# A change to a kernel

A Trainium2 kernel in raw Bass. Each change is traced through the code before it is run; then its result is given, and at the end why.

## The inputs

From the reference program:

~~~python
D_MODEL = 1024
BATCH = 1
SEQ = 256
DEPTH = 1
NSA_WIDTH = D_MODEL // 2
POOL_WIDTH = D_MODEL // 4
SGU_WIDTH = D_MODEL // 4
MIX_WIDTH = NSA_WIDTH + POOL_WIDTH + SGU_WIDTH
NSA_HEADS = 8
NSA_KV_GROUPS = 2
HEADS_PER_GROUP = NSA_HEADS // NSA_KV_GROUPS
HEAD_DIM = NSA_WIDTH // NSA_HEADS
KV_WIDTH = NSA_KV_GROUPS * HEAD_DIM
GATE_WIDTH = NSA_HEADS * 3
CMP_STRIDE = 16
CMP_LEN = 2 * CMP_STRIDE
CMP_HIDDEN = 2 * HEAD_DIM
SEL_BLOCK = 64
SEL_TOPK = 16
N_LOCAL_SEL = 2
SEL_RATIO = SEL_BLOCK // CMP_STRIDE
SEL_AGG = (1.0, 2.0, 2.0, 2.0, 1.0)
FORCE_SCORE = 1e9
WINDOW = 512
Q_BLOCK = 128
REL_BUCKETS = 32
REL_MAX_DIST = 1024
POOL_WINDOWS = (2, 4, 8, 16)
POOL_GROUPS = len(POOL_WINDOWS)
POOL_CH = POOL_WIDTH // POOL_GROUPS
SGU_GROUPS = 4
SGU_CH = SGU_WIDTH // SGU_GROUPS
SGU_CHUNK = 128
IN_WIDTHS = (NSA_WIDTH, KV_WIDTH, KV_WIDTH, KV_WIDTH, KV_WIDTH, KV_WIDTH, KV_WIDTH,
             GATE_WIDTH, POOL_WIDTH, SGU_WIDTH, SGU_WIDTH)
MEM_LEN = 256
def setup_inputs(seed=0):
    out = dict(first_inputs(seed))
    for name, value in second_inputs(seed + 1).items():
        if name != "x":
            out[name + "_2"] = value
    return out
def setup_inputs(seed=0):
    import zlib
    import numpy as np
    out = dict(_drawn_inputs(seed))
    spreads = {}
    factors = {'cmp_b1': 8.0,
     'cmp_b2': 8.0,
     'sgu_norm_b': 8.0,
     'conv_b': 6.864,
     'mlstm_head_norm_w_2': 7.432}
    for name, (base, spread) in spreads.items():
        noise = np.random.default_rng([zlib.crc32(name.encode()), seed]).standard_normal(out[name].shape)
        drawn = base * np.exp(spread * noise) if base else spread * noise
        out[name] = __import__('jax').numpy.asarray(drawn.astype(out[name].dtype))
    for name, factor in factors.items():
        out[name] = (out[name] * factor).astype(out[name].dtype)
    return out
~~~

## The kernel

This version passes the check below. Parts that the changes do not touch are left out, as marked.

~~~python
from contextlib import ExitStack
import concourse.bass as bass
from concourse import mybir
F32 = mybir.dt.float32
F32R = mybir.dt.float32r
ALU = mybir.AluOpType
ACT = mybir.ActivationFunctionType
AX = mybir.AxisListType
P = 128
S = 256
META = 16
T = META + S
D = 1024
KT = D // P
HEADS, GROUPS, HD = 8, 2, 64
# ... lines 16 to 19 left out
E_TILES = 16
# ... lines 21 to 28 left out
SLOTS = 4
# ... lines 30 to 34 left out
CHUNK = {}
NCHUNKS = 0
for _name, _n in _LAYOUT:
    CHUNK[_name] = NCHUNKS
    NCHUNKS += _n
_TILES = dict(sgu_v=1, cmp=1, vsw=1, sgu_mix=1, pool_mix=2, mv=2, mv2=2, down=8, conv_out=8, lout=2, oz=8)
TILE = {}
_t = 0
for _name, _n in _LAYOUT:
    TILE[_name] = _t
# ... lines 45 to 56 left out
NORM_X, NORM_MEM, NORM_MIX, NORM_X1, NORM_MEMOUT, NORM_X2, NORM_FFN, NORM_H0, NORM_H1, NORM_FINAL = range(10)
# ... lines 58 to 61 left out
ACT_CONV = ACT_FFN + FFN_TILES
ACT_LSTM = ACT_CONV + E_TILES
SQ_H1, SQ_FINAL = 32, 40
EARLY = 3
# ... lines 66 to 75 left out
class Chain:
    def __init__(self, eng, sem):
        self.eng, self.sem, self.count = eng, sem, 0
        self.earlier = 0
    def begin_round(self, i, notes):
        self.earlier, self.body_end = notes * i, self.count + notes
    def end_rounds(self, rounds, notes):
        assert self.count == self.body_end
        self.earlier, self.count = 0, self.count + notes * (rounds - 1)
    def note(self, ins):
        ins.then_inc(self.sem, 1)
        self.count += 1
        return ins
    def wait(self):
        self.eng.wait_ge(self.sem, self.count + self.earlier)
# ... lines 91 to 93 left out
def build(nc, weights, x_in, mem_in, meta_in, params, final_gain, rel_bias, onehot, out, bias_rows):
    with ExitStack() as ctx:
# ... lines 96 to 102 left out
        w_hi = sb("w_hi", [P, SLOTS, D], F32R)
        w_lo = sb("w_lo", [P, SLOTS, D], F32R)
# ... lines 105 to 124 left out
        small = sb("small", [P, 160])
        AR = sb("AR", [P, 12200])
        def col(name, i=0, w=1):
            return cst[:, COL[name] + i:COL[name] + i + w]
        def ar(off, *dims):
            n = 1
            for d in dims:
                n *= d
            v = AR[:, off:off + n]
            if len(dims) == 1:
                return v
            if len(dims) == 2:
                return v.rearrange("p (a b) -> p a b", a=dims[0])
            if len(dims) == 3:
                return v.rearrange("p (a b c) -> p a b c", a=dims[0], b=dims[1])
            return v.rearrange("p (a b c d) -> p a b c d", a=dims[0], b=dims[1], c=dims[2])
# ... lines 141 to 161 left out
        KTm = ar(8448, KT, S)
# ... lines 163 to 166 left out
        mv = ar(11532, 2, 2)
        rs2 = ar(11536, 2)
# ... lines 169 to 175 stand in the diff
        final_row = ar(3584, D)
        scaled = ar(0, 2, 512)
# ... lines 178 to 181 left out
        vg = sqv[:, 512:1024].rearrange("p (a b) -> p a b", a=2)
# ... lines 183 to 210 left out
        def v_meta(h, rows=slice(0, META_ROWS)):
# ... lines 212 to 240 left out
        SC = psum("scores", 1024)
# ... lines 242 to 257 left out
        hi_ready, lo_ready, chunk_done = sem("hi_ready"), sem("lo_ready"), sem("chunk_done")
# ... lines 259 to 270 left out
        act_ready, act_hi, act_lo = sem("act_ready"), sem("act_hi"), sem("act_lo")
# ... lines 272 to 277 left out
        pool_padded, pool_diff, pool_mixed = sem("pool_padded"), sem("pool_diff"), sem("pool_mixed")
        sgu_gated, mix_hi, mix_lo, kc_zero = sem("sgu_gated"), sem("mix_hi"), sem("mix_lo"), sem("kc_zero")
# ... lines 280 to 282 left out
        scores, max_ready, exped, probs, turned, copied, outs = (
            sem("scores"), sem("max_ready"), sem("exped"), sem("probs"), sem("turned"), sem("copied"), sem("outs"))
# ... lines 285 to 297 left out
        row_loaded, half_done, half_squared, half_based, final_root, final_rstd, final_ready = (
            sem("row_loaded"), sem("half_done"), sem("half_squared"), sem("half_based"), sem("final_root"), sem("final_rstd"),
            [sem("final_ready0"), sem("final_ready1")])
        vec_steps, act_steps, pool_steps = sem("vec_steps"), sem("act_steps"), sem("pool_steps")
        def acc(t):
# ... lines 303 to 308 stand in the diff
            return wide_acc("up", r, S)
        def conv_acc(r):
            return wide_acc("conv_in", r, T)
        def wait_evacuated(eng, t, i=0):
            eng.wait_ge(evacuated[t % 2], t // 2 + 1 + 2 * i)
        def wait_chunk(eng, n, i=0):
            eng.wait_ge(chunk_done, n + 1 + 4 * i)
        def freed(ins, t):
            ins.then_inc(evacuated[t % 2], 1)
        def wait_y(eng, update):
            eng.wait_ge(y_ready, 7 * update + 7)
            wait_evacuated(eng, TILE[("w_out", "mo", "down")[update]] + KT - 1)
# ... lines 321 to 323 left out
        def a_hi(k, w=S):
            return AH[:, tile_cols(k, w)]
        def a_lo(k, w=S):
            return AL[:, tile_cols(k, w)]
        def wait_rstd(eng, e):
            eng.wait_ge(rstd_ready, (NORM_X, NORM_X1, NORM_X2, NORM_H0, NORM_H1).index(e) + 1)
# ... lines 330 to 347 left out
        def _(sp):
            def load(n, i=0):
                if n >= SLOTS:
                    sp.wait_ge(lo_ready, n - SLOTS + 1 + 4 * i)
# ... lines 352 to 368 left out
            first = SLOTS + 2
# ... lines 370 to 380 left out
        def _(pool):
            chain = Chain(pool, pool_steps)
            def sum_squares(ready, lo):
                ready(0)
                for m in range(1, KT - 1):
                    ready(m)
                    ins = nc.gpsimd.tensor_tensor(SS[:, lo:T], SQ[:, 0, lo:T] if m == 1 else SS[:, lo:T], SQ[:, m, lo:T], ALU.add)
# ... lines 388 to 456 left out
        def _(act):
# ... lines 458 to 463 left out
            def ahead(n, i=0):
                if n + AHEAD < NCHUNKS:
                    hi(n + AHEAD, i)
# ... lines 467 to 537 left out
            def swap(j, name):
                wait_evacuated(act, TILE[name])
                for a, b in ((0, HD), (HD, 0)):
                    nc.scalar.activation(kS[a:a + HD, j, :], kT[b:b + HD, j, :], ACT.Copy).then_inc(swapped, 1)
# ... lines 542 to 550 left out
            nc.scalar.activation(rstd_m[:, 0:S], spread_mem(), ACT.Copy).then_inc(mem_rstd, 1)
            act.wait_ge(cmp_hidden, 1)
            nc.scalar.activation(hk, OB[1][:, 0:32], ACT.Gelu_apprx_tanh, bias=col("cmp_b1", 0)).then_inc(cmp_copied, 1)
            act.wait_ge(hc_zero, 1)
            for r in range(4):
                nc.scalar.activation(hc[:, :, r, 0:NCMP], OB[0][:, 0:32].rearrange("p (g c) -> p g c", g=2)[:, :, 0:NCMP],
                                     ACT.Gelu_apprx_tanh, bias=col("cmp_b1", 1)).then_inc(cmp_copied, 1)
# ... lines 558 to 563 left out
            nc.scalar.activation(gT[0:24, :], gT[0:24, :], ACT.Exp, scale=-1.0).then_inc(gate_exp, 1)
            def out_hi(j):
                act.wait_ge(outs, j + 1)
                nc.scalar.activation(a_hi(j), OB[j % 2][:, 0:S], ACT.Copy).then_inc(act_hi, 1)
            def fill_act(h):
                if h == 0:
# ... lines 570 to 575 left out
                    freed(last, t)
                    act.wait_ge(cp_turned, 1)
                    nc.scalar.activation(PcT[:, :, :], OB[0][:, 0:512].rearrange("p (g t) -> p g t", g=2),
                                         ACT.Copy).then_inc(cp_copied, 1)
                if h == GELU_HEAD:
                    wait_evacuated(act, TILE["sgu_v"])
                    chain.wait()
                    nc.scalar.activation(vg[:, :, :], vg[:, :, :], ACT.Gelu_apprx_tanh).then_inc(sgu_gelu, 1)
# ... lines 584 to 589 stand in the diff
                    ahead(n)
                act.wait_ge(max_ready, h + 1)
# ... lines 592 to 597 left out
                chain.wait()
# ... lines 599 to 606 left out
                if h < HEADS - 1:
                    ahead(n + 1)
                if h >= 2 and h % 2 == 0:
                    out_hi(h // 2 - 1)
# ... lines 611 to 627 stand in the diff
                ahead(n)
                to_y(t, m, "g_mix_post", n, out_acc(m))
            def v_act(name, q):
# ... lines 631 to 633 left out
                freed(nc.scalar.activation(VM[:, 2 * h:2 * h + 2, :, :].rearrange("p r b c -> p b r c"),
                                           acc(t)[:, :].rearrange("p (b r c) -> p b r c", b=2, r=2), ACT.Copy), t)
# ... lines 636 to 659 left out
            def m_copy(h):
# ... lines 661 to 663 left out
                nc.scalar.activation(PTm[:, h % 2, :, :], PTB[:, (h % 2) * 512:(h % 2) * 512 + 512].rearrange("p (m t) -> p m t", m=2),
                                     ACT.Copy).then_inc(m_copied, 1)
            def m_hi(h):
                act.wait_ge(m_outs, h + 1)
                nc.scalar.activation(AH[:, EDGE + 2 * h * S:EDGE + (2 * h + 2) * S], OB[h % 2][:, :], ACT.Copy).then_inc(act_hi, 1)
# ... lines 669 to 696 left out
            ahead(CHUNK["up"] + 1)
            take_root(NORM_X2, S, loaded=True)
            ahead(CHUNK["up"] + 2)
            keep_rstd(NORM_X2, S)
            nc.scalar.activation(small[:, 157:158], eps_col, ACT.Gelu_apprx_tanh)
            taps = col("ffn_conv", 0, 176).rearrange("p (a b) -> p a b", b=8)
# ... lines 703 to 709 stand in the diff
                                         scale=taps[:, span(p + 2 * i, 1), 4 * v + 2]).then_inc(f_init, 1)
                    if hidden is not None:
                        (ffn_gelu, ffn_hidden)[v](p - 1, i, hidden)
# ... lines 713 to 715 left out
            def ffn_hidden(p, i, dst):
                act.wait_ge(act_ready, p + 1 + 2 * i)
                nc.scalar.activation(dst, Ft[:, p % 2, :], ACT.Copy).then_inc(act_hi, 1)
# ... lines 719 to 734 left out
            ahead(CHUNK["conv_in"])
            act.wait_ge(meta_loaded, 16)
            to_hi_and_square(0, 2, "g_conv")
# ... lines 738 to 756 stand in the diff
                ahead(n)
                ahead(n + 1)
                wait_evacuated(act, t)
                nc.scalar.activation(XH[:, m, EDGE:EDGE + T], XR[:, m, :], ACT.Copy, scale=col("g_mlstm", m)).then_inc(raw_hi, 1)
# ... lines 761 to 768 left out
            for m in range(KT):
                ahead(CHUNK["lq"] + m)
                if m == 0:
                    wait_evacuated(act, TILE["lgates"])
                    nc.scalar.activation(gx[0:36, :], gx[0:36, :], ACT.Identity, bias=col("gate_b")[0:36]).then_inc(g_raw, 1)
# ... lines 774 to 777 left out
            def decay(h):
# ... lines 779 to 784 left out
                rows = SC[:, 640:640 + S]
                nc.scalar.activation(Dl[0:META_ROWS, L_META], rows[0:META_ROWS, :], ACT.Exp,
                                     bias=acol[0:META_ROWS, 2, h:h + 1]).then_inc(l_decay, 1)
                nc.scalar.activation(Dl[:, L_FIRST], rows, ACT.Exp, bias=acol[:, 0, h:h + 1]).then_inc(l_decay, 1)
                nc.scalar.activation(Dl[:, L_SECOND], rows[:, P:S], ACT.Exp, bias=acol[:, 1, h:h + 1]).then_inc(l_decay, 1)
            def probs_hi(h):
# ... lines 791 to 793 left out
                nc.scalar.activation(PH[0:META_ROWS, L_META], PF[0:META_ROWS, L_META], ACT.Copy).then_inc(l_phi, 1)
                nc.scalar.activation(PH[:, S:L_PARTS], PF[:, S:L_PARTS], ACT.Copy).then_inc(l_phi, 1)
# ... lines 796 to 826 left out
            def l_hi(h):
                for v in range(4):
                    act.wait_ge(l_turned, 2 * h + v // 2 + 1)
                    nc.scalar.activation(l_out(AH, 4 * h + v), SC[:, v * S:(v + 1) * S], ACT.Copy,
                                         scale=col("head_norm", 4 * h + v)).then_inc(act_hi, 1)
            for h in range(LHEADS):
# ... lines 833 to 840 left out
                for half, q in ((1, 1), (1, 0), (0, 1), (0, 0)):
                    if half == 0:
                        act.wait_ge(l_den, h + 1)
                    nc.scalar.activation(so[:, q, half * S:(half + 1) * S], num_acc(q, half)[:, 0:S], ACT.Square,
                                         accum_out=ssq[:, 2 * half + q:2 * half + q + 1]).then_inc(l_squared, 1)
# ... lines 846 to 848 left out
                nc.scalar.activation(lroot, msq, ACT.Sqrt, bias=eps_col, scale=1.0 / 512).then_inc(l_root, 1)
# ... lines 850 to 863 left out
            def square_half(i):
                if i % 2 == 0:
                    act.wait_ge(half_done, i // 2 + 1)
                else:
                    wait_chunk(act, CHUNK["lout"] + 8 * (i // 2) + 7)
# ... lines 869 to 878 left out
            for b in range(2):
                chain.link(square_half(2 + b))
# ... lines 881 to 887 stand in the diff
        def _(pe):
            def sum_strips(src, w, start, stop, bank=OB[1]):
                w //= STRIPS
                for r in range(STRIPS):
                    last = nc.tensor.matmul(bank[r * STRIP:(r + 1) * STRIP, 0:w], ones_d[:, 0:STRIP], src[:, r * w:(r + 1) * w],
# ... lines 893 to 902 left out
            def stat_x(e, count, w):
                for k in range(KT):
                    if k % 2 == 0:
                        pe.wait_ge(sq_ready, KT * count + k + 2)
                    last = sum_strips(SQ[:, k, T - w:T], w, k == 0, k == KT - 1)
                last.then_inc(stat_ready, 1)
            def stat_sum(e, count, last_ready, w):
                pe.wait_ge(sum_ready, count)
# ... lines 911 to 913 left out
            def stat_y(e, count):
# ... lines 915 to 919 left out
                pe.wait_ge(sum_ready, count)
                add_tokens(SS, True, False)
                pe.wait_ge(last_sq, count)
# ... lines 923 to 932 left out
            def begin(n, t, first, i=0, depth=2):
                pe.wait_ge(lo_ready, n + 1 + 4 * i)
                if first and t >= depth:
                    pe.wait_ge(evacuated[t % 2], t // 2 - depth // 2 + 1 + 2 * i)
            def three(o, n, j, h, l, start, stop):
                s = n % SLOTS
                wh, wl = w_hi[:, s, j * P:(j + 1) * P], w_lo[:, s, j * P:(j + 1) * P]
                nc.tensor.matmul(o, wh, h, start=start, stop=False)
                nc.tensor.matmul(o, wh, l, start=False, stop=False)
                return nc.tensor.matmul(o, wl, h, start=False, stop=stop)
            def side_by_side(count, n, t, o, xh, xl, u):
                for c in range(count):
                    begin(n + c, t + c, True, depth=2 if c < 2 else 4)
                for first in range(0, KT, 2):
# ... lines 947 to 953 left out
                    for k in (first, first + 1):
                        cols = slice(k * P, (k + 1) * P)
                        pe.wait_ge(raw_lo, 8 * u + k + 1)
                        for c in range(count):
                            last = nc.tensor.matmul(o(c), w_hi[:, (n + c) % SLOTS, cols], xl(k), start=False, stop=(k == KT - 1))
                            if k == KT - 1:
                                last.then_inc(chunk_done, 1)
            def chunk(n, t, xh, xl, w, i=0, k0=0, nk=KT, total=KT, ready=None, order=None, between=None, o=None, depth=2):
                begin(n, t, k0 == 0, i, depth)
                o = acc(t)[:, 0:w] if o is None else o
                order = order or range(k0, k0 + nk)
                for k in order:
                    j = k - k0
                    if between and j == KT // 2:
                        between()
                    if ready:
# ... lines 970 to 979 stand in the diff
                    if second and b == 1:
                        second()
                    for k in range(KT):
                        if between and b == 0 and k == KT // 2:
# ... lines 984 to 991 stand in the diff
                return XH[:, k, EDGE:EDGE + T - META]
            def xl(k):
                return XL[:, k, EDGE:EDGE + T - META]
# ... lines 995 to 1007 left out
            def spread_x():
                pe.wait_ge(inverted, NORM_X + 1)
                for r in range(STRIPS):
                    nc.tensor.matmul(OB[0][r % 2 * 64:r % 2 * 64 + 64, S + r // 2:S + r // 2 + 1], root[:, 0:S // STRIPS],
# ... lines 1012 to 1019 stand in the diff
            chunk(CHUNK["kw"], TILE["kw"], xh, xl, S, depth=4)
            chunk(*query(0), xh, xl, S, depth=4)
            pe.wait_ge(mem_sq, 1)
            for k in range(KT):
                last = sum_strips(KTm[:, k, :], S, k == 0, k == KT - 1, PTB)
            last.then_inc(stat_ready, 1)
            pe.wait_ge(cmp_in, 1)
            for c in range(2):
# ... lines 1028 to 1030 left out
                for k in range(KT):
                    j, cols = KT * c + k, slice(k * P, (k + 1) * P)
                    rows = slice(2048 + 64 * j, 2048 + 64 * (j + 1))
# ... lines 1034 to 1036 left out
                last.then_inc(chunk_done, 2)
# ... lines 1038 to 1090 left out
            def qk(h):
# ... lines 1092 to 1100 left out
                for b in range(2):
                    for c in range(2):
                        rows = slice(c * HD, (c + 1) * HD)
# ... lines 1104 to 1119 left out
            def pv(h):
# ... lines 1121 to 1125 left out
                if r == 0 and j >= 2:
                    pe.wait_ge(act_lo, j - 1)
# ... lines 1128 to 1141 left out
            for h in range(HEADS):
# ... lines 1143 to 1145 left out
                elif h < HEADS - 1:
# ... lines 1147 to 1158 left out
                    chunk(CHUNK[name] + c, TILE[name] + c, *x, S)
                    pv(h - 1)
                    chunk(CHUNK[name] + c + 1, TILE[name] + c + 1, *x, S)
# ... lines 1162 to 1171 stand in the diff
            pool_products()
            pv(HEADS - 1)
            def mix_ready(k):
# ... lines 1175 to 1191 stand in the diff
            def raw_ready(u):
                return lambda k: pe.wait_ge(raw_lo, 8 * u + k + 1)
# ... lines 1194 to 1213 left out
            def m_pv(h):
# ... lines 1215 to 1217 left out
                if h >= 2:
                    pe.wait_ge(act_lo, ACT_MEM + h - 1)
# ... lines 1220 to 1361 left out
            def rows_product(n, o, x, j, b, last, first=False):
                w = n % SLOTS
                hi, lo = (p(j)[:, b * P:(b + 1) * P] for p in x)
                c = slice((j % 2) * 512, (j % 2 + 1) * 512)
                nc.tensor.matmul(o, hi, w_hi[:, w, c], start=first, stop=False)
                nc.tensor.matmul(o, hi, w_lo[:, w, c], start=False, stop=False)
                return nc.tensor.matmul(o, lo, w_hi[:, w, c], start=False, stop=last)
            def rows_chunk(n, c, o, t=None):
                pe.wait_ge(lo_ready, n + 1)
# ... lines 1371 to 1376 left out
                last.then_inc(chunk_done, 1)
            for h in range(LHEADS):
                n, t = CHUNK["oz"] + 8 * h, TILE["oz"] + 2 * h
                o = [acc(t)[:, :], acc(t + 1)[:, :]]
                for c in range(4):
# ... lines 1382 to 1384 left out
                    if h == 0 and c == 1:
                        pe.wait_ge(l_vcopied, E_TILES)
# ... lines 1387 to 1396 left out
            t = TILE["lout"]
            for half in range(2):
                o = [acc(t + b)[:, :] if half == 0 else SC[:, span(b, 512)] for b in range(2)]
                for b in range(2):
                    if half == 0:
                        pe.wait_ge(evacuated[(t + b) % 2], (t + b) // 2)
# ... lines 1403 to 1420 stand in the diff
            chain = Chain(dve, vec_steps)
            V = nc.vector
            def lo(n, i=0):
                dve.wait_ge(hi_ready, n + 1 + 4 * i)
                s = n % SLOTS
                V.tensor_tensor(w_lo[:, s, :], raw[:, s, :], w_hi[:, s, :].bitcast(F32), ALU.subtract).then_inc(lo_ready, 1)
            def ahead(n, i=0):
                if n + AHEAD < NCHUNKS:
                    lo(n + AHEAD, i)
# ... lines 1430 to 1434 left out
            def apply_norm(pre, gain, a, r, h, l, k):
# ... lines 1436 to 1439 left out
                if k >= 0 and (pre == PRE_X or k % 2 == 0):
                    dve.wait_ge(normed_hi, 8 * pre + k + 1)
                    V.tensor_tensor(l(k), SQ[:, k, a:T], h(k).bitcast(F32), ALU.subtract).then_inc(normed_lo, 1)
            def raw_rest(u, gain, a, k):
                dve.wait_ge(raw_hi, 8 * u + k + 1)
                V.scalar_tensor_tensor(out=XL[:, k, EDGE:EDGE + T - a], in0=XR[:, k, a:T], scalar=col(gain, k),
                                       in1=XH[:, k, EDGE:EDGE + T - a].bitcast(F32), op0=ALU.mult, op1=ALU.subtract).then_inc(raw_lo, 1)
            def post_norm(e, update, gain, a, first=None, between=None):
# ... lines 1448 to 1453 left out
                def scale(k, n=2):
# ... lines 1455 to 1491 left out
            for v, name in enumerate(("kc", "vc")):
                n, t = CHUNK[name], TILE[name]
                wait_chunk(dve, n)
                for g in range(GROUPS):
                    rows = slice(g * HD, (g + 1) * HD)
# ... lines 1497 to 1566 left out
            for g in range(GROUPS):
                rows = slice(g * HD, (g + 1) * HD)
# ... lines 1569 to 1623 left out
            def fill_dve(h):
                if h == 1:
# ... lines 1626 to 1628 left out
                    chain.wait()
# ... lines 1630 to 1634 left out
                if h == 2:
# ... lines 1636 to 1639 left out
                    chain.wait()
# ... lines 1641 to 1646 left out
                if h == 4:
                    V.tensor_tensor(vn[:, :, :], vn[:, :, :], col("sgu_b", 0, 256).unsqueeze(1).to_broadcast([P, 2, 256]), ALU.add).then_inc(sgu_normed, 1)
# ... lines 1649 to 1653 left out
                if h == 6:
# ... lines 1655 to 1657 left out
                    V.tensor_tensor(pd, pd, pT[:, :, META:T], ALU.subtract).then_inc(pool_diff, 1)
            def fill_late(h):
                if h == 1:
                    for j in range(2):
                        n, t = CHUNK["sgu_u"] + j, TILE["sgu_u"] + j
                        wait_chunk(dve, n)
                        freed(V.tensor_tensor(uT[:, j, :], acc(t)[:, 0:S], rstd[:, META:T], ALU.mult), t)
                    dve.wait_ge(mem_hi, 1)
                    V.tensor_tensor(ML[:, :, :], mem_raw, MH[:, :, :].bitcast(F32), ALU.subtract).then_inc(mem_lo, 1)
                if h == 2:
                    for j in range(2):
                        n, t = CHUNK["pool"] + j, TILE["pool"] + j
                        wait_chunk(dve, n)
# ... lines 1671 to 1681 stand in the diff
                    freed(V.tensor_tensor(vg[:, :, :].rearrange("p j (n t) -> p j n t", n=2),
                                          acc(t)[:, :].rearrange("p (j n t) -> p j n t", j=2, n=2),
                                          sbias.unsqueeze(2).to_broadcast([P, 2, 2, P]), ALU.add), t)
# ... lines 1685 to 1700 stand in the diff
                dve.wait_ge(scores, h + 1)
                if h:
                    dve.wait_ge(turned, h)
                two = slice(h - h % 2, h - h % 2 + 2)
                sc2 = SC[:, :].rearrange("p (c s) -> p c s", c=2)
# ... lines 1706 to 1709 left out
                chain.wait()
                last.then_inc(max_ready, 1)
# ... lines 1712 to 1727 left out
                chain.wait()
# ... lines 1729 to 1731 left out
                if h < HEADS - 1:
                    ahead(n + 1)
                if h >= 2 and h % 2 == 0:
                    out_lo(h // 2 - 1)
# ... lines 1736 to 1745 stand in the diff
            post_norm(NORM_MIX, 0, "g_mem_pre", META, lambda: ahead(CHUNK["mv"]), lambda: ahead(CHUNK["mv"] + 1))
            ahead(CHUNK["mv"] + 2)
# ... lines 1748 to 1762 left out
            def m_lo(h):
                dve.wait_ge(act_hi, ACT_MEM + h + 1)
                V.tensor_tensor(AL[:, EDGE + 2 * h * S:EDGE + (2 * h + 2) * S], OB[h % 2][:, :], AH[:, EDGE + 2 * h * S:EDGE + (2 * h + 2) * S].bitcast(F32),
                                ALU.subtract).then_inc(act_lo, 1)
# ... lines 1767 to 1788 left out
                ahead(CHUNK["mo"] + m)
            post_norm(NORM_MEMOUT, 1, "g_ffn_pre", META)
# ... lines 1791 to 1796 stand in the diff
                for v in range(2):
                    n, t = CHUNK["up"] + 2 * p + v, TILE["up"] + 2 * p + v
                    wait_chunk(dve, n, i)
# ... lines 1800 to 1812 stand in the diff
                dve.wait_ge(f_init, 2 * p + v + 1 + 4 * i)
                chain.link(V.scalar_tensor_tensor(out=dst[:, 1:S], in0=Ut[:, v, 0:S - 1], scalar=taps[:, span(p + 2 * i, 1), 4 * v + 1],
# ... lines 1815 to 1817 left out
            ffn_dve(0, 0, first=True)
            ffn_dve(1, 0, second=True)
# ... lines 1820 to 1832 left out
            ahead(CHUNK["conv_in"])
            invert_root(NORM_H0, T)
            ahead(CHUNK["conv_in"] + 1)
            wait_rstd(dve, NORM_H0)
            V.tensor_tensor(rstd2, rstd[:, :], rstd[:, :], ALU.mult).then_inc(squared_rstd, 1)
# ... lines 1838 to 1854 stand in the diff
                V.scalar_tensor_tensor(out=Yc, in0=CX[:, 0:T], scalar=ctaps[:, span(i, 1), 0], in1=Yc, op0=ALU.mult, op1=ALU.add).then_inc(c_conv, 1)
                if not first:
# ... lines 1857 to 1863 stand in the diff
                chain.link(V.tensor_tensor(Yc, Yc, ZZ, ALU.mult))
                wait_chunk(dve, n + 3, i)
                freed(V.tensor_tensor(Fc, conv_acc(3), Yc, ALU.mult), t + 3)
                if not first:
                    ahead(n + 3, i)
                dve.wait_ge(act_hi, base_hi + 1 + i)
# ... lines 1870 to 1877 stand in the diff
            for m in range(KT):
# ... lines 1879 to 1881 left out
                freed(V.tensor_tensor(XR[:, m, :], acc(t)[:, 0:T], XR[:, m, :], ALU.add), t)
# ... lines 1883 to 1899 left out
            for m in range(KT):
# ... lines 1901 to 1904 left out
                if m == 1:
# ... lines 1906 to 1909 left out
                    chain.wait()
                    for a in range(0, META_ROWS, STRIP):
                        chain.note(V.memset(absent[a:a + META, :], 0.0))
                if m == 2:
# ... lines 1914 to 1916 left out
                    chain.wait()
# ... lines 1918 to 2054 left out
                        last = V.tensor_tensor(scaled[:, b, :], acc(TILE["lout"] + b)[:, :], final_row[:, 0:512], ALU.mult)
# ... lines 2056 to 2068 left out
def _pack_weights(np, a):
    ar = np.arange
# ... lines 2071 to 2078 left out
    def deep(w):
        rows = [w[r:r + D] for r in range(0, w.shape[0], D)]
# ... lines 2081 to 2085 left out
    q, kc, vc, ks, vs, kw, vw, gt, pin, u, v = np.split(w, np.cumsum([512] + [128] * 6 + [24, 256, 256]), axis=1)
# ... lines 2087 to 2091 left out
    hidden = [_tiles(np, a["cmp_w1"][0, kv].reshape(2048, P)[r:r + D], ar(P)) for r in (0, D) for kv in range(2)]
# ... lines 2093 to 2097 left out
    up = a["w_up"][0]
# ... lines 2099 to 2103 left out
        for part in (1, 2, 3, 0):
# ... lines 2105 to 2115 left out
def _pack_params(np, a):
    def cols(v):
        return v.reshape(-1, P).T
    def rows(v):
# ... lines 2120 to 2182 left out
~~~

## The check

Each version is built for the chip and then run in the instruction-level simulator with its race detector on. The run must end, and the outputs must be finite and agree with the reference within bounds. A version can fail by a data race, a semaphore race, a deadlock, NaN or inf, wrong values, a read of memory that it has not written, or a refusal by the build. The simulator fills memory that was never written with NaN and refuses most reads of bytes that still belong to an earlier tile.

## Change 1, to the kernel above

~~~diff
--- before.py
+++ after.py
@@ -169,7 +169,6 @@
         mx4 = ar(11540, 4)
         sm4 = ar(11544, 4)
         rc4 = ar(11548, 4)
-        t512 = ar(11552, 512)
         ch = ar(4096, S)
         SS = ar(11552, T)
         pick = sb("pick", [P, STRIPS])
@@ -303,6 +302,9 @@
             return ACC[t % 2]
         def wide_acc(name, r, w):
             return acc(TILE[name] + r)[:, 0:w] if r < 2 else SC[:, (r - 2) * 512:(r - 2) * 512 + w]
+        def pool_parts(j):
+            rows = [slice(r * HD, (r + 1) * HD) for r in range(2)]
+            return [(part, acc(TILE["pool_mix"] + r)[part, j * S:(j + 1) * S]) for r, part in enumerate(rows)]
         def out_acc(m):
             return (SC[:, 0:S], SC[:, 512:512 + S], OB[0][:, 0:S])[m] if m < EARLY else acc(TILE["w_out"] + m)[:, 0:S]
         def up_acc(r):
@@ -584,6 +586,10 @@
                 if h == 2:
                     act.wait_ge(sgu_var, 1)
                     nc.scalar.activation(rs2, mv[:, :, 1], ACT.Sqrt, bias=eps_col).then_inc(sgu_root, 1)
+            def keep_mem_keys(c):
+                n, t = CHUNK["mk"] + c, TILE["mk"] + c
+                wait_chunk(act, n)
+                freed(nc.scalar.activation(KTm[:, c, :], acc(t)[:, 0:S], ACT.Copy), t)
             for h in range(HEADS):
                 n = CHUNK["sgu_v"] + 2 * h
                 if h < HEADS - 1:
@@ -611,17 +617,21 @@
                 if h == 0:
                     act.wait_ge(mem_normed, 1)
                     nc.scalar.activation(MH[:, :, :], mem_raw, ACT.Copy).then_inc(mem_hi, 1)
+                if 3 <= h < HEADS - 1:
+                    keep_mem_keys(2 * (h - 3))
                 act.wait_ge(turned, h + 1)
                 nc.scalar.activation(PTx[:, :, :], PTB[:, :].rearrange("p (b t) -> p b t", b=2)[:, :, 0:384],
                                      ACT.Copy).then_inc(copied, 1)
+                if 3 <= h < HEADS - 1:
+                    keep_mem_keys(2 * (h - 3) + 1)
                 fill_act(h)
+            act.wait_ge(sgu_gated, 1)
             for j in range(2):
-                wait_evacuated(act, TILE["pool_mix"])
-                wait_evacuated(act, TILE["pool_mix"] + 1)
-                nc.scalar.activation(a_hi(4 + j), t512[:, j * S:(j + 1) * S], ACT.Copy).then_inc(mix_hi, 1)
+                nc.scalar.activation(a_hi(6 + j), vg[:, j, :], ACT.Copy).then_inc(mix_hi, 1)
+            act.wait_ge(pool_mixed, 1)
             for j in range(2):
-                act.wait_ge(sgu_gated, 1)
-                nc.scalar.activation(a_hi(6 + j), vg[:, j, :], ACT.Copy).then_inc(mix_hi, 1)
+                for rows, mixed in pool_parts(j):
+                    nc.scalar.activation(a_hi(4 + j)[rows], mixed, ACT.Copy, scale=col("pool_scale", j)[rows]).then_inc(mix_hi, 1)
             out_hi(3)
             for m in range(KT):
                 n, t = CHUNK["w_out"] + m, TILE["w_out"] + m
@@ -703,7 +713,9 @@
             def ffn_act(p, i, hidden, second=False):
                 for v in range(2):
                     n, t = CHUNK["up"] + 2 * p + v, TILE["up"] + 2 * p + v
-                    if hidden is not None and not (second and v == 0):
+                    if second and v == 0:
+                        ahead(n + 1, i)
+                    if hidden is not None and not second:
                         ahead(n, i)
                     wait_evacuated(act, t, i)
                     nc.scalar.activation((Gt, Vt)[v][:, p % 2, :], Ut[:, v, :], ACT.Identity, bias=taps[:, span(p + 2 * i, 1), 4 * v + 3],
@@ -738,19 +750,24 @@
             ahead(CHUNK["conv_in"] + 1)
             take_root(NORM_H0, T, loaded=True)
             ahead(CHUNK["conv_in"] + 2)
+            ahead(CHUNK["conv_in"] + 3)
             keep_rstd(NORM_H0, T)
             nc.scalar.activation(small[:, 157:158], eps_col, ACT.Sigmoid)
-            def conv_act(i, first=False):
+            ahead(CHUNK["conv_in"] + 4)
+            def conv_act(i, order=range(4)):
                 n, t = CHUNK["conv_in"], TILE["conv_in"]
-                for c in range(0 if first else 3):
-                    ahead(n + c, i)
+                for c in order:
+                    if c < 3:
+                        ahead(n + c, i)
                 wait_evacuated(act, t + 2, i)
                 nc.scalar.activation(SZ, ZZ, ACT.Sigmoid).then_inc(c_sig, 1)
-                ahead(n + 3, i)
+                if 3 in order:
+                    ahead(n + 3, i)
                 wait_evacuated(act, t + 3, i)
                 nc.scalar.activation(a_hi(i, T), Fc, ACT.Copy).then_inc(act_hi, 1)
-            conv_act(0, first=True)
-            with act.Fori(1, E_TILES) as i:
+            conv_act(0, ())
+            conv_act(1, (1, 2, 3))
+            with act.Fori(2, E_TILES) as i:
                 conv_act(i)
             for m in range(KT):
                 n, t = CHUNK["conv_out"] + 2 * m, TILE["conv_out"] + m
@@ -881,7 +898,6 @@
                 act.wait_ge(half_based, 1)
                 nc.scalar.activation(small[:, 46 + b:47 + b], small[:, 42 + b:43 + b], ACT.Sqrt, bias=small[:, 44 + b:45 + b],
                                      scale=1.0 / D).then_inc(final_root, 1)
-            for b in range(2):
                 act.wait_ge(final_rstd, b + 1)
                 nc.scalar.activation(final[:, b, 0:512], scaled[:, b, :], ACT.Copy, scale=small[:, 48 + b:49 + b]).then_inc(final_ready[b], 1)
         @block.tensor
@@ -970,10 +986,27 @@
                         ready(k)
                     last = three(o, n, j, xh(k), xl(k), k0 == 0 and k == order[0], k0 + nk == total and k == order[-1])
                 last.then_inc(chunk_done, 1)
+            def high_first(n, t):
+                s, o = n % SLOTS, acc(t)[:, 0:S]
+                pe.wait_ge(hi_ready, n + 1)
+                for k in range(KT):
+                    nc.tensor.matmul(o, w_hi[:, s, k * P:(k + 1) * P], xh(k), start=(k == 0), stop=False)
+                    nc.tensor.matmul(o, w_hi[:, s, k * P:(k + 1) * P], xl(k), start=False, stop=False)
+                pe.wait_ge(lo_ready, n + 1)
+                for k in range(KT):
+                    last = nc.tensor.matmul(o, w_lo[:, s, k * P:(k + 1) * P], xh(k), start=False, stop=(k == KT - 1))
+                last.then_inc(chunk_done, 1)
             def slots(part, n, cols):
                 a, b = sorted((n % SLOTS, (n + 1) % SLOTS))
                 return part[:, a:b + 1:b - a, cols]
-            def pair_tokens(n, t, xh, xl, between=None, second=None, bank=None, depth=2):
+            def pair_tokens(n, t, xh, xl, between=None, second=None, bank=None, depth=2, high=False):
+                if high:
+                    pe.wait_ge(hi_ready, n + 2)
+                    o = bank[:, 0:S].rearrange("p (r c) -> p r c", r=2)
+                    for x in (xh, xl):
+                        for k in range(KT):
+                            nc.tensor.matmul(o, x(k)[:, 0:P], slots(w_hi, n, slice(k * P, (k + 1) * P)), start=(k == 0 and x is xh),
+                                             stop=False)
                 begin(n + 1, t, True, depth=depth)
                 for b in range(2):
                     o = (acc(t) if bank is None else bank)[:, b * S:(b + 1) * S].rearrange("p (r c) -> p r c", r=2)
@@ -984,8 +1017,9 @@
                             between()
                         cols = slice(k * P, (k + 1) * P)
                         wh, wl = slots(w_hi, n, cols), slots(w_lo, n, cols)
-                        nc.tensor.matmul(o, xh(k)[:, b * P:(b + 1) * P], wh, start=(k == 0), stop=False)
-                        nc.tensor.matmul(o, xl(k)[:, b * P:(b + 1) * P], wh, start=False, stop=False)
+                        if not (high and b == 0):
+                            nc.tensor.matmul(o, xh(k)[:, b * P:(b + 1) * P], wh, start=(k == 0), stop=False)
+                            nc.tensor.matmul(o, xl(k)[:, b * P:(b + 1) * P], wh, start=False, stop=False)
                         last = nc.tensor.matmul(o, xh(k)[:, b * P:(b + 1) * P], wl, start=False, stop=(k == KT - 1))
                 last.then_inc(chunk_done, 2)
             def xh(k):
@@ -1012,8 +1046,8 @@
                                             pick[:, r:r + 1], start=True, stop=True)
                 spread_rstd(NORM_X, S)
             chunk(CHUNK["kc"], TILE["kc"], xh, xl, S, ready=x_ready)
-            chunk(CHUNK["vc"], TILE["vc"], xh, xl, S)
-            pair_tokens(CHUNK["vsw"], TILE["vsw"], xh, xl, lambda: stat_x(NORM_X, 0, S), spread_x, SC[:, 0:512], depth=4)
+            high_first(CHUNK["vc"], TILE["vc"])
+            pair_tokens(CHUNK["vsw"], TILE["vsw"], xh, xl, lambda: stat_x(NORM_X, 0, S), spread_x, SC[:, 0:512], depth=4, high=True)
             chunk(CHUNK["ks"], TILE["ks"], xh, xl, S, o=SC[:, 512:512 + S], depth=4)
             pe.wait_ge(rel_loaded, 32)
             nc.tensor.matmul(PTB[0:HEADS, 512:1024], rb[:, :], hot[0:33, :], start=True, stop=True).then_inc(bias_vec, 1)
@@ -1162,10 +1196,11 @@
                 else:
                     sgu_products()
                     pv(h - 1)
-                    pe.wait_ge(max_ready, HEADS)
                     pe.wait_ge(act_lo, 3)
-                    for m in range(EARLY):
+                    for m in (2, 0, 1):
                         pe.wait_ge(lo_ready, CHUNK["w_out"] + m + 1)
+                        if m == 0:
+                            pe.wait_ge(max_ready, HEADS)
                         for k in range(3):
                             three(out_acc(m), CHUNK["w_out"] + m, k, a_hi(k), a_lo(k), k == 0, False)
                 turn(h)
@@ -1175,17 +1210,15 @@
                 if k < 4:
                     pe.wait_ge(act_lo, k + 1)
                 else:
-                    pe.wait_ge(mix_lo, k - 3)
-            for m in range(KT):
-                n = CHUNK["w_out"] + m
-                if m >= EARLY:
-                    chunk(n, TILE["w_out"] + m, a_hi, a_lo, S)
-                    continue
-                for k in (4, 5, 6, 7, 3):
-                    if m == 0:
-                        mix_ready(k)
-                    last = three(out_acc(m), n, k, a_hi(k), a_lo(k), False, k == 3)
-                last.then_inc(chunk_done, 1)
+                    pe.wait_ge(mix_lo, {6: 1, 7: 2, 4: 4, 5: 6}[k])
+            for k in (6, 7, 4, 5, 3):
+                mix_ready(k)
+                for m in range(EARLY):
+                    last = three(out_acc(m), CHUNK["w_out"] + m, k, a_hi(k), a_lo(k), False, k == 3)
+                    if k == 3:
+                        last.then_inc(chunk_done, 1)
+            for m in range(EARLY, KT):
+                chunk(CHUNK["w_out"] + m, TILE["w_out"] + m, a_hi, a_lo, S)
             stat_y(NORM_MIX, 1)
             for q in range(2):
                 pair_tokens(CHUNK["mv"] + 2 * q, TILE["mv"] + q, mem_h, mem_l, (lambda: spread_tokens(NORM_MIX)) if q == 0 else None)
@@ -1403,18 +1436,21 @@
                     for f in range(4):
                         nc.tensor.matmul(o[b][:, f * P:(f + 1) * P], XR[:, 4 * half + f, META + b * P:META + (b + 1) * P], ident[:, :],
                                          is_transpose=True, start=(f == 0), stop=False)
-                for c in range(8):
-                    n = CHUNK["lout"] + 8 * half + c
-                    pe.wait_ge(lo_ready, n + 1)
-                    if half == 0:
-                        pe.wait_ge(act_lo, ACT_LSTM + 2 * c + 2)
+                for group in ([c] for c in range(8)) if half == 0 else ([0], [1], [2], [3], [4, 5, 6, 7]):
                     for b in range(2):
-                        for j in (2 * c, 2 * c + 1):
-                            last = rows_product(n, o[b], x, j, b, j == 15)
-                        if b == 0 and c == 7:
-                            last.then_inc(half_done, 1)
-                    last.then_inc(chunk_done, 1)
-                    if half == 0 and c == 1:
+                        for c in group:
+                            n = CHUNK["lout"] + 8 * half + c
+                            if b == 0:
+                                pe.wait_ge(lo_ready, n + 1)
+                            if b == 0 and half == 0:
+                                pe.wait_ge(act_lo, ACT_LSTM + 2 * c + 2)
+                            for j in (2 * c, 2 * c + 1):
+                                last = rows_product(n, o[b], x, j, b, j == 15)
+                            if b:
+                                last.then_inc(chunk_done, 1)
+                            elif c == 7:
+                                last.then_inc(half_done, 1)
+                    if half == 0 and group == [1]:
                         l_turn(LHEADS - 1)
         @block.vector
         def _(dve):
@@ -1671,11 +1707,6 @@
                         if j == 0:
                             dve.wait_ge(mem_lo, 1)
                         freed(V.tensor_tensor(pT[:, j, META:T], acc(t)[:, 0:S], rstd[:, META:T], ALU.mult), t)
-                if 3 <= h < HEADS - 1:
-                    for c in range(2 * (h - 3), 2 * (h - 3) + 2):
-                        n, t = CHUNK["mk"] + c, TILE["mk"] + c
-                        wait_chunk(dve, n)
-                        freed(V.tensor_copy(KTm[:, c, :], acc(t)[:, 0:S]), t)
                 if h == HEADS - 1:
                     t = TILE["sgu_mix"]
                     dve.wait_ge(sgu_mixed, 1)
@@ -1685,16 +1716,6 @@
                     wait_evacuated(dve, t)
                     dve.wait_ge(sgu_gelu, 2)
                     V.tensor_tensor(vg[:, :, :], vg[:, :, :], uT[:, :, :], ALU.mult).then_inc(sgu_gated, 1)
-                    dve.wait_ge(pool_mixed, 1)
-                    for r in range(2):
-                        t, rows = TILE["pool_mix"] + r, slice(r * HD, (r + 1) * HD)
-                        for j in range(2):
-                            last = V.tensor_scalar(t512[rows, j * S:(j + 1) * S], acc(t)[rows, j * S:(j + 1) * S],
-                                                   col("pool_scale", j)[rows], None, ALU.mult)
-                            if j == 0:
-                                chain.note(last)
-                        chain.wait()
-                        freed(last, t)
             dve.wait_ge(bias_loaded, 64)
             for h in range(HEADS):
                 n = CHUNK["sgu_v"] + 2 * h
@@ -1736,10 +1757,15 @@
                 fill_late(h)
             for j in range(2):
                 dve.wait_ge(mix_hi, 1 + j)
-                V.tensor_tensor(a_lo(4 + j), t512[:, j * S:(j + 1) * S], a_hi(4 + j).bitcast(F32), ALU.subtract).then_inc(mix_lo, 1)
+                V.tensor_tensor(a_lo(6 + j), vg[:, j, :], a_hi(6 + j).bitcast(F32), ALU.subtract).then_inc(mix_lo, 1)
             for j in range(2):
-                dve.wait_ge(mix_hi, 3 + j)
-                V.tensor_tensor(a_lo(6 + j), vg[:, j, :], a_hi(6 + j).bitcast(F32), ALU.subtract).then_inc(mix_lo, 1)
+                for r, (rows, mixed) in enumerate(pool_parts(j)):
+                    dve.wait_ge(mix_hi, 3 + 2 * j + r)
+                    V.scalar_tensor_tensor(out=a_lo(4 + j)[rows], in0=mixed, scalar=col("pool_scale", j)[rows],
+                                           in1=a_hi(4 + j)[rows].bitcast(F32), op0=ALU.mult, op1=ALU.subtract).then_inc(mix_lo, 1)
+            for r in range(2):
+                dve.wait_ge(mix_lo, 5 + r)
+                freed(V.memset(small[:, 91 + r:92 + r], 0.0), TILE["pool_mix"] + r)
             out_lo(3)
             for m in range(KT):
                 ahead(CHUNK["w_out"] + m)
@@ -1791,6 +1817,7 @@
             ahead(CHUNK["up"])
             invert_root(NORM_X2, S)
             ahead(CHUNK["up"] + 1)
+            ahead(CHUNK["up"] + 2)
             wait_rstd(dve, NORM_X2)
             taps = col("ffn_conv", 0, 176).rearrange("p (a b) -> p a b", b=8)
             def ffn_dve(p, i, first=False, second=False):
@@ -1800,13 +1827,13 @@
                     if not first:
                         dve.wait_ge(u_tapped, 2 * p + v - 1 + 4 * i)
                     freed(V.tensor_tensor(Ut[:, v, :], up_acc((2 * p + v) % 4), rstd[:, META:T], ALU.mult), t)
-                    if first and v == 0:
-                        ahead(n + 2, i)
+                    if second and v == 0:
+                        ahead(n + 1, i)
                     if v:
                         ffn_taps(p, 0, i)
                     elif not first:
                         ffn_taps(p - 1, 1, i)
-                    if not first and not (second and v == 0):
+                    if not first and not second:
                         ahead(n, i)
             def ffn_taps(p, v, i):
                 dst = (Gt, Vt)[v][:, p % 2, :]
@@ -1838,17 +1865,18 @@
             ctaps = col("conv_taps", 0, 48).rearrange("p (a b) -> p a b", b=3)
             chain.link(V.memset(CX[:, 0:2], 0.0))
             base_hi = ACT_CONV
-            def conv_dve(i, first=False):
+            def conv_dve(i, first=False, second=False):
                 n, t = CHUNK["conv_in"], TILE["conv_in"]
                 wait_chunk(dve, n, i)
                 freed(V.tensor_tensor(cT, conv_acc(0), rstd2, ALU.mult), t)
-                if not first:
+                if not first and not second:
                     ahead(n, i)
                 wait_chunk(dve, n + 1, i)
                 wait_evacuated(dve, t, i)
                 freed(V.tensor_tensor(CX[:, 2:T + 2], conv_acc(1), cT, ALU.mult), t + 1)
                 if first:
                     ahead(n + 2, i)
+                    ahead(n + 3, i)
                 wait_evacuated(dve, t + 1, i)
                 chain.link(V.tensor_scalar(Yc, CX[:, 2:T + 2], ctaps[:, span(i, 1), 2], None, ALU.mult))
                 chain.link(V.scalar_tensor_tensor(out=Yc, in0=CX[:, 1:T + 1], scalar=ctaps[:, span(i, 1), 1], in1=Yc, op0=ALU.mult, op1=ALU.add))
@@ -1857,7 +1885,7 @@
                     ahead(n + 1, i)
                 wait_chunk(dve, n + 2, i)
                 freed(V.tensor_tensor(ZZ, conv_acc(2), rstd[:, :], ALU.mult), t + 2)
-                ahead(n + (3 if first else 2), i)
+                ahead(n + (4 if first else 2), i)
                 dve.wait_ge(c_sig, 1 + i)
                 chain.link(V.tensor_tensor(ZZ, ZZ, SZ, ALU.mult))
                 dve.wait_ge(c_scaled, 1 + i)
@@ -1870,8 +1898,9 @@
                 V.tensor_tensor(a_lo(i, T), Fc, a_hi(i, T).bitcast(F32), ALU.subtract).then_inc(act_lo, 1)
             dve.wait_ge(squared_rstd, 1)
             conv_dve(0, first=True)
-            chain.count -= 4
-            with dve.Fori(1, E_TILES) as i:
+            conv_dve(1, second=True)
+            chain.count -= 8
+            with dve.Fori(2, E_TILES) as i:
                 chain.begin_round(i, 4)
                 conv_dve(i)
             chain.end_rounds(E_TILES, 4)
~~~

### Trace

1. Hunks, in order.
- `t512` (AR 11552..12064) goes.
- `pool_parts(j)` returns two PSUM slices: rows 0:64 of `acc(pool_mix)` and rows 64:128 of `acc(pool_mix+1)`.
- ACT gains `keep_mem_keys` (PSUM to `KTm`, `evacuated`); the DVE copy goes.
- ACT mix: columns 6, 7 first, then pool halves; `mix_hi` reaches 6.
- ACT FFN and conv: `ahead` calls move earlier; the conv loop starts at 2.
- ACT final: two loops merge.
- PE: `high_first` for `vc`; `high=True` for `vsw`; early `w_out` order (2, 0, 1); the remaining k of these three tiles k-outer; `lout` half 1 groups chunks 4..7.
- DVE: `mix_lo` reaches 6; two memsets of `small` 91, 92 free `pool_mix`; FFN and conv `ahead` moves; `chain.count -= 8`.

2. `t512` removal. Every printed use (ACT mix, DVE scale, DVE subtract) is replaced. `SS` still owns AR 11552 on its own.

3. `keep_mem_keys`, trips h=3..6, c = 0,1 / 2,3 / 4,5 / 6,7: all eight `mk` tiles are covered once. Can ACT stall in a cycle? PE at head h issues the first chunk, `pv(h - 1)`, the second chunk, then `turn(h)`. ACT takes chunk c before `act.wait_ge(turned, h + 1)` and c+1 after it. `pv(h-1)` needs the `copied` of head h-1, already issued. From c = 2 on, chunk c needs tile c-2 freed, by ACT one head earlier. The order is acyclic. Tile t+2 on PE starts only after tile t is freed (`begin`, depth 2), so the move of `freed` to another engine cannot let one increment stand in for another. The earlier PE read of `KTm` (square sums) precedes the `mk` matmuls, and matmuls complete in program order. Later readers of `KTm` are left out.

4. Mix counts. `mix_hi`: a_hi(6)=1, a_hi(7)=2, j0r0=3, j0r1=4, j1r0=5, j1r1=6. DVE waits 1, 2, then `3 + 2 * j + r` = 3, 4, 5, 6. `mix_lo` follows the same order. PE: `{6: 1, 7: 2, 4: 4, 5: 6}` asks for both halves of 4 and of 5. All agree. `vg` is guarded by `sgu_gated`, the PSUM inputs by `pool_mixed`.

5. Operands. ACT with a [64,1] `scale` over PSUM rows 0:64 or 64:128 is legal. `scalar_tensor_tensor` has one PSUM tensor, one SBUF tensor and an SBUF pointer scalar, all starting on the same partition; the one-PSUM-input limit holds. The value is mixed*scale minus its rounded copy, as before.

6. Freeing `pool_mix`. Waiting `mix_lo` 5 means j1r0 is done; its `mix_hi` wait implies ACT's read is done as well. 6 does this for r=1. Could ACT's free of tile `w_out`+0 reach `evacuated` before the memset's? That free needs `chunk_done`, which needs k=3, `act_lo` ≥ 4 from `out_lo(3)`, queued behind both memsets on DVE's strict FIFO. The order holds. Whether `small` 91 and 92 have another use is left out.

7. PSUM bank sharing. After `mix_hi`=3, DVE may read `acc(pool_mix)` rows 0:64, columns 0:256, while ACT goes on through j0r1 to j1r0: the same bank, rows 0:64, columns 256:512. Nothing orders those two reads. The Trainium skill's PSUM page says that two engines on one bank and quadrant collide on silicon, reads against reads included. They are both reads, so no byte is in a write race; the memory contents stay right. ACT must pass j0r1 while DVE also has two 256-column subtractions queued first, so an overlap is possible on some timings, not forced. Whether the check raises it for two reads cannot be read from the printed lines. This one stays open.

8. Early `w_out`. m=2 writes `OB[0]` before the `max_ready` wait. The last user of `OB[0]` is pair j=2; `pe.wait_ge(act_lo, 3)` says `out_lo(2)` has read it. `pv(6)` and `pv(7)` are j=3, `OB[1]`. m=0 and 1 write SC only after `max_ready` 8. The `lo_ready` for m=2 was needed in this same block before, ahead of `turn`, so no cycle is added. The k-outer loop accumulates three groups in three banks, each started once at k=0 and stopped at k=3; `chunk_done` rises in order 0, 1, 2.

9. `high_first` and `high`. `high_first` lacks an evacuation wait; the old call had `t >= 2` as its condition. The printed call order puts `kc` and `vc` first, though the layout itself is left out. `xh`, `xl` are locals of the PE function bound before the call, and `kc` has waited for every k. For `vsw`, `hi_ready, n + 2` covers both slots; 16 matmuls start once, then b=0 adds eight `wl` products with stop at k=7. b=1 then starts in the same bank, after b=0 has closed: clearing bits loses no data. Each of the three product kinds occurs once per k.

10. FFN. ACT at p=1, v=0 runs `ahead(n + 1)` = up+3, and none at v=1; formerly v=1 ran up+3. DVE: up, up+1, up+2 before `wait_rstd`, then up+3 at p=1, v=0. DVE's up+2 needs ACT's up+2, issued before `keep_rstd`, on which DVE waits next anyway. No chunk is doubled or dropped.

11. Conv. ACT: +0..+4, round 1 gives +5, +6, +7 by order (1, 2, 3), round 2 starts at +8. DVE: +0, +1, then +2, +3, +4 in round 0, +5, +6, +7 in round 1, +8 in round 2. They match. Chain: base C, two rounds C+8, minus 8 = C; trip 2 has `earlier` 8, trip 15 has 60; `end_rounds` yields C+4+60 = C+64. Right. The waits inside `hi` and PE's first-round order are left out; the printed raw products need no `rstd`, so no visible loop arises.

12. `lout` and final. Half 1 holds chunks 4..7 across four slots; chunk 7's slot was released by chunk 3, done in its own group. `half_done` fires at b=0, c=7; `chunk_done` at b=1 in order. Final: output 0 waits `final_rstd` 1 before root 1 is issued. A per-b count fits that; the DVE producer is left out.

13. Weighing. Counts, slots, accumulation groups and chunk orders close. The riskiest new access is step 7: ACT's j1r0 read beside DVE's j0r0 read of one bank, with no write among them; the data are protected by `dve.wait_ge(mix_lo, 5 + r)` before release. Hidden waits are a smaller risk. The forecast is a pass, with a bank conflict as the main alternative.

Verdict before the run: it passes the check (chance of passing: 70 in 100).

### Result

The version failed with a data race.

~~~text
PsumBankConflict: PSUM bank conflict (core 0): DVE READ(acc1) and the earlier Activation READ(acc1) both use PSUM bank 1, partitions 0-31, and nothing orders them: the earlier instruction is Activation instruction #133 and engine DVE is only synchronized with Activation instructions through #131.
Prior Instruction I-612 : ACT Activation out=[dt.float32r@AH_set+1296:[[4640, 64], [1, 256]]] in=[dt.float32@acc1_set+256:[[512, 64], [1, 256]], 0, dt.float32@cst_set+81:[[2470, 64], [1, 1]], 0] func=ActivationFunctionType.Copy  update:S[mix_hi]++1
Current Instruction I-7773 : DVE TensorScalarPtr wait:S[mix_hi]>=3 out=[dt.float32r@AL_set+1040:[[4640, 64], [1, 256]]] in=[dt.float32@acc1_set:[[512, 64], [1, 256]], dt.float32@cst_set+80:[[2470, 64], [1, 1]], dt.float32@AH_set+1040:[[4640, 64], [1, 256]]] op0=AluOpType.mult reverse0=False op1=AluOpType.subtract reverse1=False apply_transpose=False is_tensor_scalar_addr=False is_scalar_tensor_tensor=True is_tensor_tensor_scan=False negate_second_output=False  update:S[mix_lo]++1
~~~

## Trying a fix

Step 7 found it. Activation #133 (I-612, `acc1_set+256`) is its j1r0 read; DVE's I-7773 is j0r0, whose `mix_hi>=3` proves only #131. The j0r1 reads share the slip. Each bank needs its last ACT read counted: `mix_hi` 5 for r=0, 6 for r=1.

~~~diff
--- before.py
+++ after.py
@@ -1761,5 +1761,5 @@
             for j in range(2):
                 for r, (rows, mixed) in enumerate(pool_parts(j)):
-                    dve.wait_ge(mix_hi, 3 + 2 * j + r)
+                    dve.wait_ge(mix_hi, 5 + r)
                     V.scalar_tensor_tensor(out=a_lo(4 + j)[rows], in0=mixed, scalar=col("pool_scale", j)[rows],
                                            in1=a_hi(4 + j)[rows].bitcast(F32), op0=ALU.mult, op1=ALU.subtract).then_inc(mix_lo, 1)
~~~

With `5 + r`, ACT has finished both halves of a bank before DVE reads it; its remaining r=1 read uses the other bank. ACT waits for no DVE `mix_lo` meanwhile, so no cycle arises, and no increment changes. `mix_lo` stays at six. A second fault hidden behind this stop remains the main risk, in `small` 91 and 92, the later weight reordering or the final rounds. Chance of passing: 80 in 100.

The patched version passed the check.

The run confirms that waits of 5 and 6 order ACT's and DVE's reads in both banks; the patched version was not run on a chip. The patch cures the fault. It gives up the overlap of DVE's j0r0 read with ACT's j0r1 read, which lie in different banks, and of DVE's j0r0 with ACT's j1r0, which was the fault. It also gives up the overlap of DVE's j0r1 with ACT's j1r0 and of DVE's j1r0 with ACT's j1r1, both in different banks, because the r=1 wait for 6 stands between DVE's two r=0 reads. The r=1 wait had no failing run of its own.

## Why change 1 failed

The rule that decides the case is in the Trainium skill's PSUM page: two engines in one bank and quadrant must be ordered, reads included and disjoint columns no excuse.

A chip would be harmed on timings where the reads overlap: the page gives `PSUM_COLLISION`, status 1004 and mostly wrong data for the readers (not run for this kernel). In the earlier kernel only DVE read the `pool_mix` tiles in PSUM; ACT read `t512` after `wait_evacuated(act, TILE["pool_mix"])`.

The trace in hindsight. Step 7 found the exact pair and wrote "Nothing orders those two reads". It then left the point open because the check might ignore two reads, and called the overlap possible on some timings. The page it cited includes reads against reads, and the check fails a version for a data race. A missing order is enough for a race detector, so timing did not matter.

Its "the memory contents stay right" misses that colliding readers mostly receive wrong values.

Step 13 named `dve.wait_ge(mix_lo, 5 + r)` as the protection. That wait stands after the DVE reads and orders only the release. Step 4's counts were right but checked values produced, not which later ACT reads each value leaves running. The trace did not list the same gap for r=1, DVE at 4 against ACT's sixth fill; the patched version closes it by waiting for 6.

To carry over. When a change makes a second engine access a PSUM bank, list every access of both engines by bank and quadrant, and check that each pair from different engines there is ordered one way or the other, reads and disjoint columns included.
